# A change to a kernel

A Trainium2 kernel in raw Bass. Each change is traced through the code before it is run; then its result is given, and at the end why.

## The inputs

From the reference program:

~~~python
D_MODEL = 1024
BATCH = 1
SEQ = 256
DEPTH = 2
HEAD_DIM = 64
N_HEADS_A = 4
N_HEADS_B = 4
N_HEADS_C = 4
N_HEADS_D = 4
N_KV_D = 2
DIFF_DIM = HEAD_DIM // 2
IDX_HEADS = 8
IDX_DIM = 64
TOPK_MAX = 256
WINDOW = 128
BLOCK = 128
D_FF = 4 * D_MODEL
D_PLE = 256
ROPE_THETA = 10000.0
EPS = 1e-6
NEG_INF = -1e30
MIX_WIDTH = (N_HEADS_A + N_HEADS_B + N_HEADS_C + N_HEADS_D) * HEAD_DIM
SPLIT_WIDTHS = (
    N_HEADS_A * HEAD_DIM, N_HEADS_A * HEAD_DIM, N_HEADS_A * HEAD_DIM,
    IDX_HEADS * IDX_DIM, IDX_DIM, IDX_HEADS,
    N_HEADS_B * HEAD_DIM, N_HEADS_B * HEAD_DIM, N_HEADS_B * HEAD_DIM,
    N_HEADS_B,
    N_HEADS_C * HEAD_DIM, N_HEADS_C * HEAD_DIM, N_HEADS_C * HEAD_DIM,
    N_HEADS_D * HEAD_DIM, N_KV_D * HEAD_DIM, N_KV_D * HEAD_DIM,
)
D_IN = sum(SPLIT_WIDTHS)
ATTN_GROUPS = ((128, 1), (512, 4), (2048, 16))
N_GROUPS = len(ATTN_GROUPS)
HEADS_PER_GROUP = 6
N_ATTN_HEADS = N_GROUPS * HEADS_PER_GROUP
ATTN_WIDTH = N_ATTN_HEADS * HEAD_DIM
def setup_inputs(seed=0):
    out = dict(first_inputs(seed))
    for name, value in second_inputs(seed + 1).items():
        if name != "x":
            out[name + "_2"] = value
    return out
def setup_inputs(seed=0):
    import zlib
    import numpy as np
    out = dict(_drawn_inputs(seed))
    spreads = {}
    factors = {'lambda_q2': 5.467,
     'diff_subln': 2.851,
     'norm_pre_mlp': 2.765,
     'norm_post_mlp': 2.983,
     'rel_bias_2': 8.0,
     'b_in_2': 8.0,
     'sinks': 4.735}
    for name, (base, spread) in spreads.items():
        noise = np.random.default_rng([zlib.crc32(name.encode()), seed]).standard_normal(out[name].shape)
        drawn = base * np.exp(spread * noise) if base else spread * noise
        out[name] = __import__('jax').numpy.asarray(drawn.astype(out[name].dtype))
    for name, factor in factors.items():
        out[name] = (out[name] * factor).astype(out[name].dtype)
    return out
~~~

## The kernel

This version passes the check below. Parts that the changes do not touch are left out, as marked.

~~~python
import math
from contextlib import ExitStack
import numpy as np
import concourse.bass as bass
from concourse import mybir
F32 = mybir.dt.float32
F32R = mybir.dt.float32r
BF16 = mybir.dt.bfloat16
I32 = mybir.dt.int32
ALU = mybir.AluOpType
ACT = mybir.ActivationFunctionType
AX = mybir.AxisListType
# ... lines 13 to 52 left out
U_OUT, U_MLP, U_PLE0, U_DN7, U_PLE1, UNITS1 = 14, 18, 48, 49, 51, 56
# ... lines 54 to 117 left out
def program(nc, a, out):
    bias_rows = nc.dram_tensor("bias_rows", (18, P, 512), F32, kind="Internal").ap()
    with ExitStack() as ctx:
# ... lines 121 to 285 left out
        def _(sp):
# ... lines 287 to 305 left out
            with sp.Fori(0, DEPTH) as L:
# ... lines 307 to 338 left out
                unit(0, L, U_PLE1, rows(a["w_ple_proj"], L, 0, 2, COLS, COLS), 2, COLS, U_PLE1 % RAW)
                for n in range(4):
                    u = U_PLE1 + 1 + n
# ... lines 342 to 418 left out
        def size(blk, c):
            if blk == 0:
                return UK * LAST1 if c in (12, 13) else 2 * COLS if c in (U_PLE0, U_PLE1) else UNIT
# ... lines 422 to 425 left out
            small_unit = c >= UNITS2 - 2 or (c >= V_FFN + 4 and c % RAW < 2)
            return 2 * COLS if small_unit else UNIT
        def logit_set(q, x):
            m = JOBS2[q][1]
            n = (m + 1) * P
            g = G[:, 2 * x:2 * x + 2, :].rearrange("p b s -> p (b s)")
            return g[:, 0:3 * n].rearrange("p (g s) -> p g s", g=3)
        def heads_out(q):
            return T[:, (T2_JOB + job_end(JOBS2, q)) % 2, 0:P]
        def logit(q, u):
            return G[:, 2 * (q % 2) + u % 2, u // 2 * S:(u // 2 + 1) * S]
        def rope(eng, engine, scratch, col, heads, d, tab):
            h = d // 2
            x = Z[:, :, col:col + heads * d].rearrange("p m (h d) -> p m h d", d=d)
            u = scratch[:, 0:TILES * heads * d].rearrange("p (m h d) -> p m h d", m=TILES, d=d)
            sin = lambda a_, b_: sind[:, :, tab + a_:tab + b_].unsqueeze(2).to_broadcast([P, TILES, heads, b_ - a_])
            cos = cosd[:, :, tab:tab + d].unsqueeze(2).to_broadcast([P, TILES, heads, d])
            engine.tensor_tensor(u[:, :, :, 0:h], x[:, :, :, h:d], sin(0, h), ALU.mult)
            engine.tensor_tensor(u[:, :, :, h:d], x[:, :, :, 0:h], sin(h, d), ALU.mult)
            eng.drain()
            engine.tensor_tensor(x, x, cos, ALU.mult)
            eng.drain()
            return engine.tensor_tensor(x, x, u, ALU.add)
        def pair(n):
            return A[:, :, :] if n == 2 else G[:, 2 * n:2 * n + 2, :]
        @block.tensor
        def _(pe):
            def unit(blk, L, i, c, hx, lx, k0, kb, cols, dst, first, last):
                hi = whi[:, c % PARTS, 0:kb * cols].rearrange("p (k n) -> p k n", n=cols)
                lo = wlo[:, c % PARTS, 0:kb * cols].rearrange("p (k n) -> p k n", n=cols)
                pe.wait_ge(s_hi.sem, s_hi.at(blk, L, 4 * i + c + 1))
                for k in range(kb):
                    for m in range(TILES):
                        rows = slice(m * P, (m + 1) * P)
                        nc.tensor.matmul(dst(m), hx[:, k0 + k, rows], hi[:, k, :], start=first and k == 0, stop=False)
                        nc.tensor.matmul(dst(m), lx[:, k0 + k, rows], hi[:, k, :], start=False, stop=False)
                pe.wait_ge(s_lo.sem, s_lo.at(blk, L, 4 * i + c + 1))
                for k in range(kb):
                    for m in range(TILES):
                        mm = nc.tensor.matmul(dst(m), hx[:, k0 + k, m * P:(m + 1) * P], lo[:, k, :],
                                              start=False, stop=last and k == kb - 1)
                mm.then_inc(s_used.sem, 1)
            def half_unit(blk, L, m, c, hx, lx, k0, kb, dst, first, last):
                hi = whi[:, c % PARTS, 0:kb * COLS].rearrange("p (k n) -> p k n", n=COLS)
                lo = wlo[:, c % PARTS, 0:kb * COLS].rearrange("p (k n) -> p k n", n=COLS)
                rows = slice(m * P, (m + 1) * P)
                pe.wait_ge(s_hi.sem, s_hi.at(blk, L, c + 1))
                for k in range(kb):
                    nc.tensor.matmul(dst(m), hx[:, k0 + k, rows], hi[:, k, :], start=first and k == 0, stop=False)
                    nc.tensor.matmul(dst(m), lx[:, k0 + k, rows], hi[:, k, :], start=False, stop=False)
                pe.wait_ge(s_lo.sem, s_lo.at(blk, L, c + 1))
                for k in range(kb):
                    mm = nc.tensor.matmul(dst(m), hx[:, k0 + k, rows], lo[:, k, :], start=False,
                                          stop=last and k == kb - 1)
                if m == 1:
                    mm.then_inc(s_used.sem, 1)
                return mm
            def last_columns(blk, L, c, hx, lx, k0, kb, banks, first=False):
                for m in range(TILES):
                    for n in range(2):
                        mm = half_unit(blk, L, m, c + n, hx, lx, k0, kb, bank_pair(banks[n]), first, True)
                    if m == 0:
                        mm.then_inc(s_half.sem, 1)
            def bank_pair(n, cols=COLS):
                return lambda m: pair(n)[:, m, 0:cols]
            def chunk(blk, L, i, c, group, cols=COLS, hx=XH, lx=XL):
                for k in range(2):
                    unit(blk, L, i, c + k, hx, lx, UK * k, UK, cols, bank_pair(group, cols), k == 0, k == 1)
            def transposes(blk, L, i, t, blocks):
                pe.wait_ge(s_tfree.sem, s_tfree.at(blk, L, 2 * i + t - 1))
                for n, src in enumerate(blocks):
                    tr = nc.tensor.transpose(T[:, t % 2, n * P:(n + 1) * P], src, ident[:])
                tr.then_inc(s_t.sem, 1)
            def both(src, blocks):
                return [src[:, m, b * P:(b + 1) * P] for b in blocks for m in range(TILES)]
            def row_turn(blk, L, t, m):
                for b in range(2):
                    transposes(blk, L, 0, t + 2 * m + b, [X[:, m, (UK * b + k) * P:(UK * b + k + 1) * P] for k in range(UK)])
            def first_chunk(blk, L, c, t, xh, x, group=0):
                pe.wait_ge(s_xh.sem, s_xh.at(blk, L, xh))
# ... lines 506 to 512 stand in the diff
                        half_unit(blk, L, m, c + k, XH, XL, UK * k, UK, bank_pair(group), k == 0, k == 1)
            def second_chunk(blk, L, c, between, group=0):
                unit(blk, L, 0, c, XH, XL, 0, UK, COLS, bank_pair(group), True, False)
                between()
                unit(blk, L, 0, c + 1, XH, XL, UK, UK, COLS, bank_pair(group), False, True)
            def turn(blk, L, i, t, src, nblocks, per=2):
                for b in range(0, nblocks, per):
                    transposes(blk, L, i, t + b // per, both(src, range(b, min(b + per, nblocks))))
            def job_outputs(blk, L, q, jobs, t0):
                kind, m, x = jobs[q]
                pe.wait_ge(s_tfree.sem, s_tfree.at(blk, L, t0 + job_end(jobs, q)))
                if jobs is JOBS1 and q == 0:
                    pe.wait_ge(s_evac.sem, s_evac.at(0, L, CH1))
                pe.wait_ge(s_o.sem, s_o.at(blk, L, q - 1))
                if kind == "E":
                    for h in range(2):
                        for g in range(3):
                            for kt in range(m + 1):
                                mm = nc.tensor.matmul(heads_out(q)[:, h * HD:(h + 1) * HD],
                                                      PT2[m][:, h, kt, g * P:(g + 1) * P],
                                                      ZV[:, kt, (g * HG + 2 * x + h) * HD:][:, 0:HD],
                                                      start=g == 0 and kt == 0, stop=g == 2 and kt == m)
                    mm.then_inc(s_pv.sem, 1)
                    return
                for u in range(4):
                    for kt in range(m + 1):
                        col = {"A": A_V + u * HD, "B": B_V + u * HD, "D": D_V + u // 2 * HD,
                               "C": C_V + (2 * (u // 2) + x) * HD}[kind]
                        mm = nc.tensor.matmul(A[:, q % 2, u * HD:(u + 1) * HD], PT[:, q % 2, kt, u * P:(u + 1) * P],
                                              Z[:, kt, col:col + HD], start=kt == 0, stop=kt == m)
                mm.then_inc(s_pv.sem, 1)
            def job_turn(blk, L, q, jobs, t0, probs):
                kind, m, _ = jobs[q]
                pe.wait_ge(s_exp.sem, s_exp.at(blk, L, q + 1))
                for kt in range(m + 1):
                    t = t0 + job_banks(jobs, q) + kt
                    transposes(blk, L, 0, t, [probs[:, q % 2, u, kt * P:(kt + 1) * P] for u in range(4)])
            def pair_turn(L, q, kt):
                m = JOBS2[q][1]
                pe.wait_ge(s_exp.sem, s_exp.at(1, L, q + 1))
                pe.wait_ge(s_o.sem, s_o.at(1, L, q))
                for h in range(2):
                    t = T2_JOB + job_banks(JOBS2, q) + 2 * kt + h
                    transposes(1, L, 0, t, [PR2[m][:, h, g, kt * P:(kt + 1) * P] for g in range(3)])
            pe.wait_ge(s_bconst, 48)
            nc.tensor.matmul(T[0:18, 0, :], arena[0:32, 256:274], arena[0:32, 512:1024], start=True, stop=True).then_inc(s_bmm, 1)
            pe.sem_inc(s_used.sem, s_used.credit)
            pe.wait_ge(s_xin, 64)
            pe.wait_ge(s_bvec, 1)
            def logits1(L, q):
                kind, m, x = JOBS1[q]
                n = (m + 1) * P
                rows = slice(m * P, (m + 1) * P)
                if kind == "A":
                    pe.wait_ge(s_am.sem, s_am.at(0, L, m + 1))
                if kind in "CD":
                    q0 = Q_TURN_C if kind == "C" else Q_TURN_D
                    pe.wait_ge(s_tfree.sem, s_tfree.at(0, L, T_JOB + job_banks(JOBS1, q0)))
                if kind == "B":
                    pe.wait_ge(s_const3, 48)
                    pe.wait_ge(s_lf.sem, s_lf.at(0, L, 3))
                pe.wait_ge(s_exp.sem, s_exp.at(0, L, q - 1))
                for u in range(4):
                    if kind == "C":
                        qb, kb = 13 + u // 2, 15 + u // 2
                        part = slice(32 * (2 * x + u % 2), 32 * (2 * x + u % 2) + 32)
                    else:
                        qb, kb = {"A": (5 + u // 2, 7 + u // 2), "B": (9 + u // 2, 11 + u // 2),
                                  "D": (17 + u // 2, 19 + u // 2)}[kind]
                        part = slice(HD * (u % 2), HD * (u % 2) + HD)
                    nc.tensor.matmul(logit(q, u)[:, 0:n], QT[part, qb, rows], QT[part, kb, 0:n], start=u < 2, stop=False,
                                     skip_group_check=True)
                def onto(u, lo_, hi_, lhsT, rhs, last):
                    return nc.tensor.matmul(logit(q, u)[:, lo_:hi_], lhsT, rhs, start=False, stop=last and u >= 2,
                                            skip_group_check=True)
                for u in range(4):
                    if kind == "A":
                        mm = onto(u, 0, n, identb[:], amask[:, m, 0:n], True)
                        continue
                    if kind == "B":
# ... lines 593 to 621 left out
            with pe.Fori(0, DEPTH) as L:
# ... lines 623 to 711 left out
                unit(0, L, 0, U_PLE1, YH, YL, 0, 2, COLS, bank_pair(0), True, True)
                pe.wait_ge(s_sq.sem, s_sq.at(0, L, 7))
                pe.wait_ge(s_ng.sem, s_ng.at(0, L, 7))
                first_chunk(0, L, U_PLE1 + 1, T_PX, 2, 2, 1)
                pe.wait_ge(s_pp.sem, s_pp.at(0, L, 2))
                for m in range(TILES):
                    for k in range(2):
                        mm = half_unit(0, L, m, U_PLE1 + 3 + k, XH, XL, UK * k, UK, bank_pair(0), k == 0, k == 1)
# ... lines 720 to 835 left out
        def _(act):
# ... lines 837 to 922 left out
            with act.Fori(0, DEPTH) as L:
# ... lines 924 to 1032 left out
                hi(0, L, 0, U_PLE1)
# ... lines 1034 to 1036 left out
                hi(0, L, 0, U_PLE1 + 1)
                row_hi(0, L, T_PX, 0)
                root(0, L, 7, 4, 1, 1)
                act.wait_ge(s_used.sem, s_used.at(0, L, U_PLE1 + 1))
                act_(PP[:, :, COLS:DM], pair(0), ACT.Copy).then_inc(s_pp.sem, 1)
                hi(0, L, 0, U_PLE1 + 2)
                row_hi(0, L, T_PX, 1)
                his(0, L, 0, U_PLE1 + 3, U_PLE1 + 4)
                for n in range(2):
                    act.wait_ge(s_sgf.sem, s_sgf.at(0, L, n))
                    for m in range(TILES):
                        if n == 1 and m == 0:
                            act.wait_ge(s_half.sem, s_half.at(0, L, 3))
                        else:
                            act.wait_ge(s_used.sem, s_used.at(0, L, U_PLE1 + 3 + 2 * n))
# ... lines 1052 to 1202 left out
        def _(dve):
            tt, ts, stt = nc.vector.tensor_tensor, nc.vector.tensor_scalar, nc.vector.scalar_tensor_tensor
            def lo(blk, L, i, c):
                n, slot = size(blk, c), c % RAW
                dve.wait_ge(s_hi.sem, s_hi.at(blk, L, 4 * i + c + 1))
                tt(wlo[:, c % PARTS, 0:n], raw[:, slot, 0:n], whi[:, c % PARTS, 0:n].bitcast(F32),
                   ALU.subtract).then_inc(s_lo.sem, 1)
            def los(blk, L, i, *cs):
                for c in cs:
                    lo(blk, L, i, c)
# ... lines 1213 to 1365 left out
            with dve.Fori(0, DEPTH) as L:
                row_lo(0, L, 0, 0, prec[:, 0])
                los(0, L, 0, 0, 1)
# ... lines 1369 to 1372 left out
                los(0, L, 0, *range(2, 8))
# ... lines 1374 to 1382 left out
                los(0, L, 0, 8, 9, 10)
# ... lines 1384 to 1439 left out
                        lo(0, L, 0, 13)
                    elif q == 3:
                        dve.wait_ge(s_evac.sem, s_evac.at(0, L, CH1))
                        rope(dve, nc.vector, RT, D_Q, 4, HD, 0).then_inc(s_rope.sem, 1)
                    if q in (0, 1, 4, 5):
                        pick(1, TOPK // 4)
                    if q == 5:
                        mask(1)
                    elif q in (6, 7):
                        lo(0, L, 0, 8 + q)
                run_jobs(0, L, JOBS1, T_JOB, PT, beside)
                turn_lo(0, L, 0, T_MIX, UK, XH, XL)
                dve.drain()
                tt(CS, CO, CO, ALU.mult)
                dve.drain()
                nc.vector.tensor_reduce(stat[:, 0, 1, :], CS.rearrange("p m h d -> p (m h) d"), AX.X, ALU.add)
                dve.drain()
                mean(1, 8, HD).then_inc(s_ms.sem, 1)
                invert(0, L, 2, 1, 8)
                dve.drain()
                co = CO.rearrange("p m h d -> p (m h) d")
                tt(co, co, stat[:, 2, 1, :].unsqueeze(2).to_broadcast([P, 8, HD]), ALU.mult)
                dve.drain()
                c0 = MIX0 + MIXCOL["C"]
                for m in range(TILES):
                    ins = tt(Z[:, m, c0:c0 + 256].rearrange("p (h d) -> p h d", d=HD), CO[:, m],
                             cur[:, 16:80].unsqueeze(1).to_broadcast([P, 4, HD]), ALU.mult)
                ins.then_inc(s_mix.sem, 1)
                lo(0, L, 0, U_OUT + 2)
                turn_lo(0, L, 0, T_MIX + 2, UK, XH[:, UK:KB], XL[:, UK:KB])
                lo(0, L, 0, U_OUT + 3)
                dve.wait_ge(s_gain.sem, s_gain.at(0, L, 2))
                times_gain(L, 2, 0, 0, 0, 1)
                times_gain(L, 2, 0, 0, 1, 0)
                row_mean(2, 0)
                invert(0, L, 3, 2, 1, 0)
                add_normed(2, 0)
                lo(0, L, 0, U_MLP)
                times_gain(L, 2, 0, 1, 0, 1)
                times_gain(L, 2, 0, 1, 1, 0)
                row_mean(2, 1)
                row_lo(0, L, T_N2, 0, prec[:, 1])
                invert(0, L, 4, 2, 1, 1)
                add_normed(2, 1)
                lo(0, L, 0, U_MLP + 1)
                row_lo(0, L, T_N2, 1, prec[:, 1])
                dve.wait_ge(s_ss.sem, s_ss.at(0, L, 2))
                mean(3, 2, DM).then_inc(s_ms.sem, 1)
                invert(0, L, 5, 3, 2).then_inc(s_rs.sem, 1)
                dve.drain()
                def inner(i, j, bank=0):
                    dve.wait_ge(s_act.sem, s_act.at(0, L, i + j + 1))
                    for m in range(TILES):
                        ins = stt(out=H[:, m, :], in0=pair(bank)[:, m, :], scalar=stat[:, 2, 3, m:m + 1], in1=H[:, m, :],
                                  op0=ALU.mult, op1=ALU.mult)
                    ins.then_inc(s_h.sem, 1)
                lo(0, L, 0, U_MLP + 2)
                inner(0, 0, 2)
                turn_lo(0, L, 0, T_P, 2, YH, YL, per=1)
                lo(0, L, 0, U_MLP + 3)
                turn_lo(0, L, 0, T_MLP, UK, MH, ML)
                with dve.Fori(0, 6) as i:
                    los(0, L, i, U_MLP + 4, U_MLP + 5)
                    inner(i, 1)
                    los(0, L, i, U_MLP + 6, U_MLP + 7)
                    turn_lo(0, L, i, T_MLP + 2, UK, MH, ML)
                los(0, L, 0, U_MLP + 28, U_MLP + 29)
                inner(0, 7)
                lo(0, L, 0, U_PLE0)
                turn_lo(0, L, 0, T_MLP + 14, UK, MH, ML)
                los(0, L, 0, U_DN7, U_DN7 + 1)
                times_gain(L, 4, 1, 0, 0, 1)
                times_gain(L, 4, 1, 0, 1, 2)
                row_mean(4, 0)
                invert(0, L, 6, 4, 1, 0)
                add_normed(4, 0)
                lo(0, L, 0, U_PLE1)
                times_gain(L, 4, 1, 1, 0, 1)
                times_gain(L, 4, 1, 1, 1, 2)
                row_mean(4, 1)
                row_lo(0, L, T_PX, 0)
                invert(0, L, 7, 4, 1, 1)
                add_normed(4, 1)
                lo(0, L, 0, U_PLE1 + 1)
                row_lo(0, L, T_PX, 1)
                los(0, L, 0, U_PLE1 + 2, U_PLE1 + 3, U_PLE1 + 4)
                def gated_add(n, m):
                    cols = slice(n * COLS, (n + 1) * COLS)
                    dve.wait_ge(s_sg.sem, s_sg.at(0, L, 2 * n + m + 1))
                    ins = tt(TMP[:, m], SG[:, m], PP[:, m, cols], ALU.mult)
                    if m == 1:
                        ins.then_inc(s_sgf.sem, 1)
                    dve.drain()
                    return tt(X[:, m, cols], X[:, m, cols], TMP[:, m], ALU.add)
                gated_add(0, 0)
                gated_add(0, 1)
                gated_add(1, 0).then_inc(s_xh.sem, 1)
                gated_add(1, 1).then_inc(s_x.sem, 1)
            with dve.Fori(0, DEPTH) as L:
                row_lo(1, L, 0, 0)
                los(1, L, 0, 0, 1)
                row_lo(1, L, 0, 1)
                def project(i, c, dst, cols=COLS):
                    dve.wait_ge(s_used.sem, s_used.at(1, L, 4 * i + 2 * c + 2))
                    dve.wait_ge(s_bin[c % 2].sem, s_bin[c % 2].at(1, L, i + c // 2 + 1))
                    bank = 2 if SEG1 <= c < SEG1 + ATT_UNITS // 2 else c % 2
                    tt(dst, pair(bank)[:, :, 0:cols], BIN[:, c % 2, 0:cols].unsqueeze(1).to_broadcast([P, TILES, cols]),
                       ALU.add).then_inc(s_evac.sem, 1)
                with dve.Fori(0, 2) as i:
                    for c in range(2):
                        los(1, L, i, 2 * c + 2, 2 * c + 3)
                        project(i, c, ZQK[:, :, bass.ds(i * 1024 + c * COLS, COLS)])
                los(1, L, 0, 10, 11)
                dve.wait_ge(s_used.sem, s_used.at(1, L, 10))
                dve.wait_ge(s_bin[0].sem, s_bin[0].at(1, L, 3))
                half = BIN[:, 0, :].unsqueeze(1).to_broadcast([P, TILES, COLS])
                tt(ZQK[:, :, 2048:2304], pair(0)[:, :, 0:256], half[:, :, 0:256], ALU.add)
                tt(ZV[:, :, 0:256], pair(0)[:, :, 256:512], half[:, :, 256:512], ALU.add).then_inc(s_evac.sem, 1)
                lo(1, L, 0, 12)
                project(0, 5, ZV[:, :, 256:768])
                lo(1, L, 0, 13)
                project(0, 6, ZV[:, :, 768:1152], LAST2)
                def rotate(i, c):
                    x = QK[:, :, bass.ds(i * 1024 + c * COLS, COLS)].rearrange("p m (h e d) -> p m h e d", e=2, d=P)
                    x1, x2 = x[:, :, :, 0], x[:, :, :, 1]
                    cos, sin = (rot[:, n].unsqueeze(2).to_broadcast([P, TILES, 2, P]) for n in range(2))
                    u = RTR[:]
                    tt(u[:, 0], x2, sin, ALU.mult)
                    tt(u[:, 1], x1, sin, ALU.mult)
                    dve.drain()
                    tt(x1, x1, cos, ALU.mult)
                    tt(x2, x2, cos, ALU.mult)
                    dve.drain()
                    tt(x1, x1, u[:, 0], ALU.subtract)
                    ins = tt(x2, x2, u[:, 1], ALU.add)
                    return ins
                los(1, L, 0, V_RET, V_RET + 1)
                dve.wait_ge(s_dec, 16)
                for q in range(len(JOBS2) + 2):
                    c = q // 2
                    if q >= 2:
                        pair_outputs(L, q - 2)
                    if q % 2:
                        project(0, SEG1 + c, QK[:, :, c * COLS:(c + 1) * COLS])
                    if q < len(JOBS2):
                        pair_prep(L, q)
                    lo(1, L, 0, V_RET + 2 + q)
                    if q % 2:
                        dve.drain()
                        rotate(0, c).then_inc(s_rot.sem, 1)
                lo(1, L, 0, V_RET + 10)
                turn_lo(1, L, 0, T2_YA, 3, MH, ML, per=1)
                def decayed(h):
                    dve.wait_ge(s_sc.sem, s_sc.at(1, L, h + 1))
                    tt(SCT[:, h, 0:S], A[:, h % 2, 0:S], decay[:, h].rearrange("p a b -> p (a b)"), ALU.mult)
                    tt(SCT[:, h, S:S + P], A[:, h % 2, S:S + P], decay[:, h, 0], ALU.mult).then_inc(s_sd2.sem, 1)
                for c in range(11, 15):
                    if c > 11:
                        los(1, L, 0, 2 * c + 2, 2 * c + 3)
                    project(0, c, VR[:, :, (c - 11) * COLS:(c - 10) * COLS])
                    if c == 11:
                        lo(1, L, 0, V_RET + 11)
                    if c in (12, 13):
                        decayed(2 * (c - 12))
                        decayed(2 * (c - 12) + 1)
                def normalise(h):
                    dve.wait_ge(s_ro.sem, s_ro.at(1, L, h + 1))
                    for m in range(TILES):
                        nc.vector.bn_stats(bns[:, 2 * (h % 2) + m, :], A[:, m, :])
# ... lines 1609 to 1648 left out
                for n in range(2):
                    los(1, L, 0, *(range(V_RP + 2, V_RP + 6) if n == 0 else [V_OUT]))
# ... lines 1651 to 1655 left out
                    if n == 0:
                        los(1, L, 0, V_RP + 6, V_RP + 7)
# ... lines 1658 to 1707 left out
                with dve.Fori(0, FJ - 2) as i:
                    los(1, L, i, V_FFN + 4, V_FFN + 5)
                    inner2(i, 1)
                    los(1, L, i, V_FFN + 6, V_FFN + 7)
                    turn_lo(1, L, i, T2_FFN + 2, 2, MH, ML, per=1)
                e = 4 * (FJ - 2)
                los(1, L, 0, V_FFN + 4 + e, V_FFN + 5 + e)
                inner2(0, FJ - 1)
                los(1, L, 0, V_FFN + 6 + e, V_FFN + 7 + e)
# ... lines 1717 to 1739 left out
~~~

## The check

Each version is built for the chip and then run in the instruction-level simulator with its race detector on. The run must end, and the outputs must be finite and agree with the reference within bounds. A version can fail by a data race, a semaphore race, a deadlock, NaN or inf, wrong values, a read of memory that it has not written, or a refusal by the build. The simulator fills memory that was never written with NaN and refuses most reads of bytes that still belong to an earlier tile. The race detector takes semaphore waits and drains, with what follows from them, as order. Queue order serves between TensorE's matmuls and transposes, except in the row-tile case below; on another engine it does not order a compute instruction's write after an earlier compute instruction's read, whatever the distance. It also counts as data races, when nothing orders them, two engines on one PSUM bank and 32-partition quadrant, reads included; two matmuls from different row tiles of one tiling mode into one bank and quadrant; and two Pool instructions in which different Q7 cores both read or both write the same 16 partitions, the cores being counted from each operand's start partition. A wait on an engine's compute instruction covers its earlier compute instructions. Most reads of SBUF or PSUM bytes last written under another tensor's name are refused, padding included.

## Change 1, to the kernel above

~~~diff
--- before.py
+++ after.py
@@ -506,7 +506,7 @@
                 row_turn(blk, L, t, 0)
                 for m in range(TILES):
                     for k in range(2):
-                        if (m, k) == (0, 1):
+                        if (m, k) == (1, 0):
                             pe.wait_ge(s_x.sem, s_x.at(blk, L, x))
                             row_turn(blk, L, t, 1)
                         pe.wait_ge(s_tfree.sem, s_tfree.at(blk, L, t + 2 * m + k + 1))
~~~

### Trace

1. The diff has one hunk, in `first_chunk` on the TensorE queue. The guard `(m, k) == (0, 1)` becomes `(m, k) == (1, 0)`. It moves `pe.wait_ge(s_x.sem, ...)` and `row_turn(blk, L, t, 1)` behind the half unit of m=0, k=1. Touched: semaphores `s_x`, `s_t`, `s_tfree`, the T banks `t % 2`, and the matmuls reading units c and c+1 from `whi`/`wlo`. No shape or index changes.

2. Queue order in the old version, with t the base: transposes t and t+1; wait tfree t+1; half_unit(m0, c); wait `s_x`; transposes t+2 and t+3; wait tfree t+2; half_unit(m0, c+1); wait tfree t+3; half_unit(m1, c); wait tfree t+4; half_unit(m1, c+1). New order: transposes t, t+1; half_unit(m0, c); tfree t+2; half_unit(m0, c+1); `s_x`; transposes t+2, t+3; tfree t+3; half_unit(m1, c); tfree t+4; half_unit(m1, c+1).

3. Are the T waits still sound? Transposes t+2 wait for tfree t+1 and transposes t+3 for tfree t+2, through `s_tfree.at(blk, L, 2 * i + t - 1)`. The loop's own wait `t + 2 * m + k + 1` gives t+3 for (1,0) and t+4 for (1,1), both after their transposes are issued. Nothing here waits on a bank not yet turned, and the m=0 matmuls read columns 0:128 of XH/XL, which transposes t and t+1 feed. That closes.

4. Do the counts on `s_used` move? `half_unit` increments only for m == 1, and those two calls keep their order c, c+1. No change.

5. What does half_unit(m0, c+1) need that used to come after the second row's transposes? It waits `s_hi.at(blk, L, c + 1)` and `s_lo.at(blk, L, c + 1)` with its c being the unit number, so the vector engine must have finished `lo` of unit c+1 before TensorE reaches the second row's transposes. Each printed producer order has to be checked.

6. Second block's opening: `row_lo(1, L, 0, 0)`, `los(1, L, 0, 0, 1)`, `row_lo(1, L, 0, 1)`. If its first chunk is units 0 and 1, both lows precede the second row's `row_lo`. First block's opening prints `los(0, L, 0, 0, 1)` right after the first `row_lo`, likewise before the left-out lines. MLP part: `lo(0, L, 0, U_MLP)`, `row_lo(..., T_N2, 0, ...)`, `lo(0, L, 0, U_MLP + 1)`, `row_lo(..., T_N2, 1, ...)`. For units 18 and 19 the lows also precede. The PE calls for these are left out, but these orders would hold.

7. PLE part: the printed call is `first_chunk(0, L, U_PLE1 + 1, T_PX, 2, 2, 1)`, so c = 52 and c+1 = 53. The vector queue has `lo(0, L, 0, U_PLE1)` (51), `row_lo(0, L, T_PX, 0)`, `lo(0, L, 0, U_PLE1 + 1)` (52), `row_lo(0, L, T_PX, 1)`, and only then `los(0, L, 0, U_PLE1 + 2, ...)` (53). With units 0..52 done, `s_lo` stands at the value for 53 units; half_unit(m0, 53) waits for `s_lo.at(0, L, 54)`.

8. Can `row_lo(0, L, T_PX, 1)` finish without the moved transposes? Its body is left out. Its role is shown by its arguments and by PE: it makes the low part of row 1 from T banks T_PX+2 and T_PX+3, whose transposes signal `s_t` in `transposes`. Correct use of those banks requires it to follow them. After the change TensorE issues them only behind half_unit(m0, 53).

9. Is the activation side a way out? It runs `hi(0, L, 0, U_PLE1 + 2)` before `row_hi(0, L, T_PX, 1)`, so the hi wait for 53 can be met. That does not produce the low part; `s_lo` increments come from `lo` on the vector queue, which the Trainium skill calls strict FIFO. In the old order transposes t+2 and t+3 went out before the wait for unit 53's low, so no circle existed.

10. The circle: TensorE waits for low 53; the vector queue reaches low 53 only past row 1's low part; that needs transposes T_PX+2 and T_PX+3, behind TensorE's wait. It closes in the first trip of the `DEPTH` loop on every schedule. No earlier printed access is put at risk, since the m=0 data and banks are unchanged. The one unseen support is the body of `row_lo`. The forecast is a hang.

Verdict before the run: it deadlocks (chance of passing: 4 in 100).

### Result

The version deadlocked.

~~~text
DeadlockException: Deadlock detected!
simulate(): machine quiescent with 17 timeline(s) still parked — deadlock:
  Core 0: DVE waits for ACT, ACT waits for PE, PE waits for DVE.
  The program has branches, so an instruction said to be still to come may never run.
  Core 0: DVE is stuck at I-7760 (TensorTensor, kernel.py:1233): s_thi (Sem110) is 32 and must be >= 33. ACT I-5375 (Activation, kernel.py:838) adds 1 on each pass of its loop, and ACT is stuck in that loop at I-5926; 52 more instructions would add to it.
  Core 0: 
~~~

## Trying a fix

Step 10 found this circle: DVE's unmet `s_thi` wait (32, needs 33) is likely `row_lo(0, L, T_PX, 1)`, with ACT behind PE and PE behind DVE. The message is cut before PE's line. A repair that keeps the change whole must supply unit 53's low part before that `row_lo`.

~~~diff
--- before.py
+++ after.py
@@ -1521,7 +1521,7 @@
                 invert(0, L, 7, 4, 1, 1)
                 add_normed(4, 1)
-                lo(0, L, 0, U_PLE1 + 1)
+                los(0, L, 0, U_PLE1 + 1, U_PLE1 + 2)
                 row_lo(0, L, T_PX, 1)
-                los(0, L, 0, U_PLE1 + 2, U_PLE1 + 3, U_PLE1 + 4)
+                los(0, L, 0, U_PLE1 + 3, U_PLE1 + 4)
                 def gated_add(n, m):
                     cols = slice(n * COLS, (n + 1) * COLS)
~~~

ACT already issues `hi(0, L, 0, U_PLE1 + 2)` before `row_hi(0, L, T_PX, 1)`, so the earlier `lo` can be served without row 1's transposes. TensorE then passes `half_unit` of unit 53 and issues them. The order of `s_lo` increments is unchanged, and the slot's earlier readers are likely covered by the wait inside `hi`. The remaining risk is the second block, whose `first_chunk` calls and ACT order are left out and could hide the same circle. Chance of passing: 77 in 100.

The patched version passed the check.

The pass confirms that the circle is gone and that the second block, which the forecast feared, does not deadlock in this version; it was not run on a chip. The patch cures the fault and keeps the change whole. It gives up one freedom: row 1's low part now queues behind unit 53's. The forecast's remark on the slot's earlier readers guessed at the left-out body of `hi`.

## Why change 1 failed

The rule comes from the code's waits and in-order queues: the Trainium skill (TensorE page) has ScalarE and VectorE as strict FIFO and MATMULs in program order. An instruction that a wait depends on must not stand behind that wait through any chain of queues. Before the change, TensorE issued the second row's transposes ahead of its wait for unit 53, which protected these lines. A chip would hang as well (not run).

The trace in hindsight. Step 7 decided it, with step 10 closing the circle. Step 8 rested on the left-out body of `row_lo`; the message shows a vector TensorTensor waiting on `s_thi`, which an activation instruction raises, so the circle has one more link, ACT, than step 10 names. Step 10 was also wrong to call the body of `row_lo` the one unseen support, since the activation line that raises `s_thi` is left out too. Step 6 left the MLP calls on TensorE unseen. The patched version keeps the low order printed there, and its pass supports that these places do not deadlock. The message names neither `row_lo(0, L, T_PX, 1)` nor the trip, and it is cut before TensorE's own wait. The patch moves only unit 53's low part, past that one call, so its pass bears out that the vector queue stood there and that TensorE needed that part.

To carry over. When an instruction is moved behind a wait on its own queue, check at every call whether the engine that is to meet that wait first waits, directly or through another engine, for the moved instruction. Here the moved instructions were transposes and the wait was for a weight part.
